# A change to a kernel

A Trainium2 kernel in Tile. Each change is traced through the code before it is run; then its result is given, and at the end why.

## The inputs

From the reference program:

~~~python
D_MODEL = 1024
BATCH = 1
SEQ = 2048
DEPTH = 2
DEC_BATCH = 8
DEC_SEQ = 8
PAST_LEN = 1024
PAGE_SIZE = 128
N_EVEN = (DEPTH + 1) // 2
N_ODD = DEPTH // 2
POOL_WIDTH = D_MODEL // 2
POOL_WINDOWS = (2, 4, 8, 16)
POOL_GROUPS = len(POOL_WINDOWS)
POOL_GROUP_DIM = POOL_WIDTH // POOL_GROUPS
POOL_BUF = max(POOL_WINDOWS) - 1
DA_HEADS = 4
DA_QK_DIM = 64
DA_V_DIM = 2 * DA_QK_DIM
DA_WIDTH = DA_HEADS * DA_V_DIM
DA_QK_WIDTH = DA_HEADS * 2 * DA_QK_DIM
ROT_DIM = DA_QK_DIM // 4
ROPE_THETA = 500000.0
Q_BLOCK = 128
GLA_HEADS = 4
GLA_K_DIM = D_MODEL // 2 // GLA_HEADS
GLA_V_DIM = D_MODEL // GLA_HEADS
GLA_GATE_RANK = 16
GLA_TAU = 16.0
GLA_CHUNK = 64
EVEN_IN = 2 * POOL_WIDTH + 2 * DA_QK_WIDTH + 2 * DA_WIDTH
EVEN_SPLITS = (POOL_WIDTH, 2 * POOL_WIDTH, 2 * POOL_WIDTH + DA_QK_WIDTH,
               2 * POOL_WIDTH + 2 * DA_QK_WIDTH, 2 * POOL_WIDTH + 2 * DA_QK_WIDTH + DA_WIDTH)
EVEN_OUT_IN = POOL_WIDTH + DA_WIDTH
ODD_OUT_IN = GLA_HEADS * GLA_V_DIM
def setup_inputs(seed: int = 0) -> dict:
    key = jax.random.key(seed)
    ks = jax.random.split(key, 24)
    def nrm(k, shape, scale=1.0):
        return jax.random.normal(k, shape, jnp.float32) * scale
    n_pages = PAST_LEN // PAGE_SIZE
    n_used = DEC_BATCH * n_pages
    n_pool = n_used + max(1, n_used // 4)
    page_table = jax.random.permutation(ks[0], n_pool)[:n_used].reshape(DEC_BATCH, n_pages).astype(jnp.int32)
    return {
        'x_prompt': nrm(ks[1], (BATCH, SEQ, D_MODEL)),
        'x_sample': nrm(ks[2], (DEC_BATCH, DEC_SEQ, D_MODEL)),
        'cache_k': nrm(ks[3], (n_pool, N_EVEN, PAGE_SIZE, DA_HEADS, 2 * DA_QK_DIM)),
        'cache_v': nrm(ks[4], (n_pool, N_EVEN, PAGE_SIZE, DA_HEADS, DA_V_DIM)),
        'state_pool': nrm(ks[5], (DEC_BATCH, N_EVEN, POOL_BUF, POOL_WIDTH)),
        'state_gla': nrm(ks[6], (DEC_BATCH, N_ODD, GLA_HEADS, GLA_K_DIM, GLA_V_DIM)),
        'page_table': page_table,
        'w_in_even': nrm(ks[7], (N_EVEN, D_MODEL, EVEN_IN), D_MODEL ** -0.5),
        'w_pool_lin': nrm(ks[8], (N_EVEN, POOL_GROUPS, POOL_GROUP_DIM, POOL_GROUP_DIM), POOL_GROUP_DIM ** -0.5),
        'pool_scale': 1.0 + nrm(ks[9], (N_EVEN, POOL_WIDTH), 0.1),
        'diff_lambda_params': nrm(ks[10], (N_EVEN, 4, DA_QK_DIM), 0.1),
        'subln_w': 1.0 + nrm(ks[11], (N_EVEN, DA_V_DIM), 0.1),
        'w_out_even': nrm(ks[12], (N_EVEN, EVEN_OUT_IN, D_MODEL), EVEN_OUT_IN ** -0.5 * DN_BETA),
        'w_in_odd': nrm(ks[13], (N_ODD, D_MODEL, ODD_IN), D_MODEL ** -0.5),
        'w_gate_a': nrm(ks[14], (N_ODD, D_MODEL, GLA_GATE_RANK), D_MODEL ** -0.5),
        'w_gate_b': nrm(ks[15], (N_ODD, GLA_GATE_RANK, GLA_HEADS * GLA_K_DIM), GLA_GATE_RANK ** -0.5),
        'b_gate': nrm(ks[16], (N_ODD, GLA_HEADS * GLA_K_DIM), 0.1),
        'gla_norm_w': 1.0 + nrm(ks[17], (N_ODD, GLA_V_DIM), 0.1),
        'w_out_odd': nrm(ks[18], (N_ODD, ODD_OUT_IN, D_MODEL), ODD_OUT_IN ** -0.5 * DN_BETA),
        'ln_g': 1.0 + nrm(ks[19], (DEPTH, D_MODEL), 0.1),
        'ln_b': nrm(ks[20], (DEPTH, D_MODEL), 0.1),
    }
def setup_inputs(seed=0):
    import zlib
    import numpy as np
    out = dict(_drawn_inputs(seed))
    spreads = {}
    factors = {'pool_scale': 3.263, 'diff_lambda_params': 3.005, 'subln_w': 3.006, 'gla_norm_w': 2.932}
    for name, (base, spread) in spreads.items():
        noise = np.random.default_rng([zlib.crc32(name.encode()), seed]).standard_normal(out[name].shape)
        drawn = base * np.exp(spread * noise) if base else spread * noise
        out[name] = jnp.asarray(drawn.astype(out[name].dtype))
    for name, factor in factors.items():
        out[name] = (out[name] * factor).astype(out[name].dtype)
    return out
~~~

## The kernel

This version passes the check below. Parts that the changes do not touch are left out, as marked.

~~~python
import math
from contextlib import ExitStack
import numpy as np
import concourse.bacc as bacc
import concourse.bass as bass
import concourse.tile as tile
from concourse import bass_utils, mybir
from concourse.masks import make_identity
F32 = mybir.dt.float32
F32R = mybir.dt.float32r
BF16 = mybir.dt.bfloat16
I32 = mybir.dt.int32
U8 = mybir.dt.uint8
AF = mybir.ActivationFunctionType
ALU = mybir.AluOpType
AX = mybir.AxisListType
PSUM = bass.MemoryType.PSUM
DRAM = bass.MemoryType.DRAM
NP = 2048
# ... lines 20 to 22 left out
TT = [(128 * i, 128) for i in range(16)] + [(2048, 64)]
# ... lines 24 to 27 left out
QK_SCALE = 64 ** -0.5
LAM_INIT = 0.8 - 0.6 * math.exp(-0.3 * 0)
def split(nc, raw, hi, lo, eng="act", lo_eng=None):
    if eng == "act":
        h = nc.scalar.activation(hi, raw, AF.Copy)
    elif eng == "pool":
        h = nc.gpsimd.tensor_scalar(out=hi, in0=raw, scalar1=1.0, scalar2=1.0, op0=ALU.mult, op1=ALU.mult)
    else:
        h = nc.vector.tensor_copy(hi, raw)
    return h, (lo_eng or nc.vector).tensor_tensor(out=lo, in0=raw, in1=hi, op=ALU.subtract)
def mm3(nc, ps, lh, ll, rh, rl, n, first=True, last=True, **kw):
    for k in range(n):
        nc.tensor.matmul(ps, lh(k), rh(k), start=(first and k == 0), stop=False, **kw)
        nc.tensor.matmul(ps, lh(k), rl(k), start=False, stop=False, **kw)
        nc.tensor.matmul(ps, ll(k), rh(k), start=False, stop=(last and k == n - 1), **kw)
def mm2(nc, ps, lhl, rh, rl, n, first=True, last=True):
    for k in range(n):
        nc.tensor.matmul(ps, lhl(k), rh(k), start=(first and k == 0), stop=False)
        nc.tensor.matmul(ps, lhl(k), rl(k), start=False, stop=(last and k == n - 1))
def join(nc, out, tmp, p):
    nc.scalar.activation(tmp, p[64:128], AF.Copy)
    nc.vector.tensor_tensor(out=out, in0=p[0:64], in1=tmp, op=ALU.add)
class XSplit:
    def __init__(self, tc, pools, raws, src, pre):
        self.tc, self.pools, self.raws, self.src, self.pre = tc, pools, raws, src, pre
        self.hi, self.lo = {}, {}
    def place(self, c, pool=None):
        pool = pool or self.pools[c]
        for z, part in (("h", self.hi), ("l", self.lo)):
            part[c] = pool.tile([128, 8, CH[c][1]], F32R, name=f"{self.pre}{z}{c}")
    def load(self, c, pool=None, before=None):
        nc = self.tc.nc
        t0, n = CH[c]
        if c not in self.hi:
            self.place(c, pool)
        h, l = self.hi[c], self.lo[c]
        for k in range(0, 8, 2):
            if before:
                before(k)
            raw = self.raws[(k // 2) % len(self.raws)]
            r = raw.tile([128, 2, n], F32, tag="raw", name=f"{self.pre}r{c}_{k}")
            load = nc.sync.dma_start(r, self.src[k:k + 2, :, t0:t0 + n].rearrange("k p t -> p k t"))
            split(nc, r, h[:, k:k + 2, :], l[:, k:k + 2, :], "act" if k % 4 or before else "dve")
        return load
    def tok(self, t0, n):
        for c, (c0, cn) in enumerate(CH):
            if c0 <= t0 < c0 + cn:
                o = t0 - c0
                return (lambda k: self.hi[c][:, k, o:o + n]), (lambda k: self.lo[c][:, k, o:o + n])
    def both(self, t, t0, n):
        c, o = next((c, t0 - c0) for c, (c0, cn) in enumerate(CH) if c0 <= t0 < c0 + cn)
        self.tc.nc.vector.tensor_copy(t[:, :, 0:n], self.hi[c][:, :, o:o + n])
        self.tc.nc.vector.tensor_copy(t[:, :, n:2 * n], self.lo[c][:, :, o:o + n])
# ... lines 81 to 84 left out
    def tile(self, shape, dt, name, **_):
        t = self.pool.tile([128, 1024], F32, tag=self.tag, name=name)
        t = (t if dt == F32 else t.bitcast(dt))[:, :math.prod(shape[1:])]
        return t if len(shape) == 2 else t.rearrange("p (a b) -> p a b", a=shape[1])
def places(wp):
    def f(i):
        return tuple(wp.tile([128, 1024], F32R, tag=f"w{z}", name=f"w{z}{i}") for z in "hl")
    return f
PARTS = {1: ("a11", "b11"), 2: ("a12", "b21"), 3: ("s4", "b22"), 4: ("a22", "t4"), 5: ("s1", "t1"), 6: ("s2", "t2"),
         7: ("s3", "t3")}
ORDER = (1, 2, 6, 7, 4, 5, 3)
FIRST = {1: "p", 2: "q", 5: "r"}
CHAIN = {1: "p", 6: "p", 7: "p", 4: "p", 2: "q", 5: "r", 3: "r"}
PIECE = 12 * 228.0
class XParts:
    def __init__(self, tc, src, slot, pre):
        self.tc, self.src, self.slot, self.pre = tc, src, slot, pre
        self.room, self.hi, self.lo = {}, {}, {}
    def fetch(self, h, x, k, for_, queue):
        r = self.slot(f"{self.pre}{for_}{x}r{h}_{k}", 512)
# ... lines 105 to 114 stand in the diff
            return self.hi[x][:, k, :], self.lo[x][:, k, :]
        for k in range(4):
            if x[0] == "s":
                ah, al = part("a11", k)
            if x[0] == "a":
                r = self.fetch(h, x, k, "", queue)
            else:
                r = self.slot(f"{self.pre}{x}r{h}_{k}", 512)
                if x == "s4":
                    (bh, bl), (sh, sl) = part("a12", k), part("s2", k)
                    two(r, bh, ALU.subtract, sh)
                    two(r, r, ALU.subtract, sl)
                    two(r, r, ALU.add, bl)
                elif x == "s3":
                    two(r, ah, ALU.subtract, self.fetch(h, "a21", k, x, queue))
                    two(r, r, ALU.add, al)
                else:
                    two(r, self.fetch(h, "a21", k, x, queue), ALU.add, self.fetch(h, "a22", k, x, queue))
                    if x == "s2":
                        two(r, r, ALU.subtract, ah)
                        two(r, r, ALU.subtract, al)
            self.last = split(nc, r, hl[0][:, k, :], hl[1][:, k, :])
            yield
def fast(nc, X, w, fm, bank, qbank, room, sink, order=ORDER, scale=lambda j: 1.0, side=None):
# ... lines 139 to 143 left out
    def mul(m, j, wm, k):
        p, a = ps[CHAIN[m], j], PARTS[m][0]
        js = slice(128 * j, 128 * j + 128)
        xs = [(lambda _, z=z: z[a][:, k, :] if fm else z[a][:, k, js]) for z in (X.hi, X.lo)]
        ws = [(lambda _, z=z: wm[z](k)[:, js] if fm else wm[z](k)) for z in range(2)]
        l, r = (ws, xs) if fm else (xs, ws)
        mm3(nc, p, *l, *r, 1, first=(m in FIRST and k == 0), last=(k == 3), skip_group_check=True)
    def done(m, j):
        p = ps[CHAIN[m], j]
        if m in (1, 6, 7):
            t[m, j] = room({1: "t", 6: "u", 7: "v"}[m], j)
# ... lines 155 to 157 left out
        else:
            o = t[{2: 1, 5: 7, 3: 6}[m], j]
            if m == 2 and scale(j) != 1.0:
                nc.vector.scalar_tensor_tensor(out=o, in0=p, scalar=scale(j), in1=o, op0=ALU.mult, op1=ALU.add)
            else:
                nc.vector.tensor_tensor(out=o, in0=p, in1=o, op=ALU.add)
            sink({2: "11", 5: "22", 3: "12"}[m], j, o)
    for m in order:
        wm = w(PARTS[m][1])
        if side:
            side(m, wm, True)
# ... lines 169 to 177 left out
        if side:
            side(m, wm, False)
def plain(nc, X, w, bank, room, sink, scale):
    for f in "12":
        ps = {(z, j): bank(z, j, f) for z in "12" for j in range(4)}
        for i in "12":
            wm = w("b" + i + f)
            for u in (0, 2):
                first = f + i == "11" and u == 0
                for ks in ((0,), (1,)) if first else ((u, u + 1),):
                    for z in "12":
                        a = "a" + z + i
                        for j in range(4):
                            js = slice(128 * j, 128 * j + 128)
                            for k in ks:
                                mm3(nc, ps[z, j], lambda _: wm[0](k)[:, js], lambda _: wm[1](k)[:, js],
                                    lambda _: X.hi[a][:, k, :], lambda _: X.lo[a][:, k, :], 1,
                                    first=(i == "1" and k == 0), last=(i == "2" and k == 3), skip_group_check=True)
                            if i == "2" and u:
                                p = ps[z, j]
                                if (z + f, j > 0) != ("21", True):
                                    p = room({"11": "t", "12": "v", "21": "g", "22": "u"}[z + f], j)
# ... lines 200 to 203 left out
class SampleSide:
    def __init__(self, nc, x, qbank, place, slot, done, name):
        self.__dict__.update(locals())
    def mul(self, p, k0, wm, first):
        for k in range(4):
            for z in range(2):
                self.nc.tensor.matmul(p, self.x[:, k0 + k, :], wm[z](k), start=(first and k + z == 0),
# ... lines 211 to 215 left out
    def __call__(self, m, wm, before):
        if (m, before) == (1, False):
            self.p = self.qbank(f"{self.name}x")
            self.mul(self.p, 0, wm, True)
            self.e = self.place(f"{self.name}e")
# ... lines 221 to 227 left out
        elif (m, before) == (3, True):
            self.mul(self.p, 4, wm, False)
            self.nc.vector.tensor_tensor(out=self.e, in0=self.p, in1=self.e, op=ALU.add)
            self.done(1, self.sum(self.e, 1))
def differences(nc, b11, b12, b21, b22):
    nc.vector.tensor_tensor(out=b11, in0=b12, in1=b11, op=ALU.subtract)
    nc.vector.tensor_tensor(out=b12, in0=b22, in1=b12, op=ALU.subtract)
    nc.vector.tensor_tensor(out=b22, in0=b22, in1=b11, op=ALU.subtract)
    nc.vector.tensor_tensor(out=b21, in0=b21, in1=b22, op=ALU.subtract)
    return {"t2": b22, "t3": b12, "t4": b21, "t1": b11}
QUARTERS = ("b11", "b12", "b21", "b22")
class WParts:
    def __init__(self, tc, dr, src, pre, groups=3):
        self.tc, self.src, self.pre = tc, src, pre
        self.t = [{x: dr.tile([128, 2048], F32, name=f"{pre}{x}{g}") for x in ("t1", "t2", "t3", "t4")}
                  for g in range(groups)]
    def at(self, g, x):
        return self.src[g, QUARTERS.index(x)] if x[0] == "b" else self.t[g][x]
    def loader(self, W, g):
        def w(x):
            return W.tm([self.at(g, x)[:, 1024 * u:1024 * u + 1024] for u in range(2)])
        return w
    def make_wide(self, tile, groups, x):
        nc = self.tc.nc
        for i, (g, c) in enumerate((g, c) for g in groups for c in range(0, 2048, 512)):
            b = tile(f"{self.pre}n{g}_{c}")
            with ExitStack() as after:
                for ins in x if i < 2 else ():
                    after.enter_context(self.tc.issue_after(ins.ins))
                (nc.scalar if i < 2 else nc.gpsimd).dma_start(
                    b, self.src[g, :, :, c:c + 512].rearrange("q p c -> p q c"))
# ... lines 259 to 262 left out
    def make(self, pool, groups, n=256):
        nc = self.tc.nc
        for g in groups:
            for c in range(0, 2048, n):
                b = []
                with self.tc.issue_after(self.last.ins):
                    for x in QUARTERS:
                        b.append(pool.tile([128, n], F32, tag=x, name=f"{self.pre}m{x}{g}_{c}"))
                        nc.gpsimd.dma_start(b[-1], self.at(g, x)[:, c:c + n])
                for x, v in differences(nc, *b).items():
                    nc.gpsimd.dma_start(self.t[g][x][:, c:c + n], v)
                yield
class Weights:
    def __init__(self, tc, raw, place, i=0, **kw):
# ... lines 277 to 292 stand in the diff
        return self.cut(*self.unit(src))
    def cut(self, h, l):
        return (lambda k: h[:, 128 * k:128 * k + 128]), (lambda k: l[:, 128 * k:128 * k + 128])
    def tm(self, srcs):
        return self.two([self.unit(s) for s in srcs])
    def two(self, u):
        return ((lambda k: u[k // 2][0][:, 512 * (k % 2):512 * (k % 2) + 512]),
                (lambda k: u[k // 2][1][:, 512 * (k % 2):512 * (k % 2) + 512]))
def layers(tc, d):
    nc = tc.nc
    rw = dict(reuse_waits="tile")
    right, fill_banks, odd = ExitStack(), ExitStack(), ExitStack()
    dr = odd.enter_context(tc.tile_pool(name="parts", bufs=1, space=DRAM))
    with ExitStack() as left:
        raw = left.enter_context(tc.tile_pool(name="p0raw", bufs=2))
        wp = left.enter_context(tc.tile_pool(name="p0w", bufs=3))
        few = ExitStack()
        ev = few.enter_context(tc.tile_pool(name="p0e", bufs=7))
        W = Weights(tc, raw, places(wp))
        W.hi_act = True
        def slot(name, n=528, dt=F32):
            return ev.tile([128, 544], dt, tag="g", name=name)[:, :n]
        psf = fill_banks.enter_context(tc.tile_pool(name="apsf", bufs=2, space=PSUM, side="right", **rw))
        for m, j in project_even(tc, d, dr, W, slot, psf):
            if (m, j) == (7, 3):
                keep = odd.enter_context(tc.tile_pool(name="keep", bufs=2, side="right", **rw))
                A = Attention(tc, d, right, psf, keep)
                A.load_k(0, 0)
                A.minus_lambda()
                A.load_q(0, 0)
            elif (m, j) == (5, 3):
                A.room_weights()
                units = A.units([0], [1])
# ... lines 326 to 339 stand in the diff
        wp = left.enter_context(tc.tile_pool(name="aow", bufs=4, **rw))
        op = left.enter_context(tc.tile_pool(name="ao", bufs=2, **rw))
        sm = left.enter_context(tc.tile_pool(name="aosm", bufs=4, **rw))
        A.mixp = op
        O = Odd(tc, d, odd, keep, A.ident)
        def last():
            yield from A.units([2, 3], [])
            O.first_weights()
            yield from A.drain()
            A.over = True
        fill = out_attention(tc, d, A, wp, op, sm)
        weave(last(), fill, 2 * HEAD_COST, 17 * (8 * 640 + 1320.0), drain=False)
        right.close()
        O.start()
        for _ in fill:
# ... lines 355 to 358 left out
def project_even(tc, d, dr, W, slot, psf):
    nc = tc.nc
    xr, banks = ExitStack(), ExitStack()
    with ExitStack() as own:
        def room(*names, **kw):
            for x in names:
                c = xr if kw else ExitStack()
                closing[x] = c
                X.room[x] = c.enter_context(tc.tile_pool(name=f"p0{x}", bufs=1, **kw))
        X = XParts(tc, d["xT"], slot, "x")
        P = WParts(tc, dr, d["w0_q"], "p")
        closing = {}
        pad = xr.enter_context(tc.tile_pool(name="p0pad", bufs=1, side="right"))
        psc = pad.tile([128, TOP // 4], F32, name="psc")
        room("s3", "s2", "a12", "a11", side="right")
        tu = own.enter_context(tc.tile_pool(name="p0t", bufs=4))
        cst = own.enter_context(tc.tile_pool(name="p0c", bufs=1))
        comb = own.enter_context(tc.tile_pool(name="p0m", bufs=1))
        room("s4", "s1", "a22")
# ... lines 378 to 391 left out
        def place(z, j):
            return tu.tile([128, 528 if z in "tg" else 512], F32, tag=z, name=f"{z}{j}")
        def place512(z, j):
            return place(z, j)[:, :512]
        a = {x: X.make(0, x, nc.sync, {"a21": "s1"}.get(x)) for x in ("a11", "a21", "a12", "a22")}
        early = {}
        def rows(k, *xs):
            for x in xs:
                next(a[x])
        def unit(x, u, n=1):
            early.setdefault(x, []).append(W.unit(P.at(0, x)[:, 1024 * u:1024 * u + 1024], n=n,
                                                  between=lambda: rows(0, "a11", "a21")))
        unit("b11", 0, 2)
        rows(1, "a11", "a21")
        unit("b11", 1)
        for k in (2, 3):
            rows(k, "a11", "a21")
        unit("b21", 0)
        for k in range(4):
            rows(k, "a12", "a22")
        def first_weights(x):
            while len(early.setdefault(x, [])) < 2:
                unit(x, len(early[x]))
            return W.two(early.pop(x))
        def wide(name):
            wide.turn = 1 - wide.turn
            return X.room["s4"].tile([128, 4, 512], F32, tag="s4" + "hl"[wide.turn], name=name)
        wide.turn = 1
        def all_parts():
            yield from P.make_wide(wide, (1, 2), X.last)
            yield from P.make(comb, (0,))
# ... lines 423 to 428 left out
        def small():
# ... lines 430 to 434 left out
            split(nc, xr_s, x_s[:, :, :NS], x_s[:, :, NS:])
# ... lines 436 to 474 left out
        def turned(done):
            both = {}
            def f(z, o):
                later.append(lambda: rows(z, o))
            def rows(z, o):
                p = qbank(f"st{z}")
                for j in range(4):
                    nc.tensor.transpose(p[:, NS * j:NS * j + NS], o[:, 128 * j:128 * j + 128], ident[:NS, :NS])
                both[z] = slot(f"stt{z}", 4 * NS).rearrange("p (j t) -> p j t", j=4) if z else \
                    cst.tile([128, 4, NS], F32, tag="stt", name="stt0")
                nc.scalar.activation(both[z], p[:, :4 * NS].rearrange("p (j t) -> p j t", j=4), AF.Copy)
                if z:
                    done(both[0], both[1])
            return f
        def sample_queries_keys(a, b):
            rotate(4, NP, NS, a[:, 0, :], b[:, 0, :])
            for j in range(1, 4):
                e = slot(f"evs{j}", NS)
                nc.vector.tensor_scalar(out=e, in0=a[:, j, :], scalar1=QK_SCALE, scalar2=None, op0=ALU.mult)
                as_is("q", j, NP, NS, e)
                as_is("k", j, NP, NS, b[:, j, :])
        def windows(g, u, nd, name):
            a = u
            s = 1
            while s < WINDOWS[g]:
# ... lines 500 to 503 left out
                sl = (slice(None),) * (len(nd) - 1)
                lo = 2 * s - 1
                nc.vector.tensor_tensor(out=o[sl + (slice(lo, L),)], in0=a[sl + (slice(lo, L),)],
                                        in1=a[sl + (slice(lo - s, L - s),)], op=ALU.add)
# ... lines 508 to 510 left out
        def parted(g, c, n, dd):
            dh = slot(f"dh{g}_{c}", n, F32R)
            dl = slot(f"dl{g}_{c}", n, F32R)
            split(nc, dd, dh, dl)
            return dh, dl
        def linear_map(g, c, n, lin, dh, dl):
            p = qbank(f"pl{g}_{c}")[:, :n]
            mm3(nc, p, lambda k: lin[:, 0, g, :], lambda k: lin[:, 1, g, :], lambda k: dh, lambda k: dl, 1)
# ... lines 519 to 522 left out
        def pool_mix(g, c, ut, lin):
            w = WINDOWS[g]
            def windowed():
# ... lines 526 to 530 left out
                nc.vector.scalar_tensor_tensor(out=dd, in0=dd, scalar=1.0 / w, in1=ut[:, 15:527],
                                               op0=ALU.mult, op1=ALU.subtract)
                state["parts", g] = parted(g, c, 512, dd)
            def mapped():
                p = linear_map(g, c, 512, lin, *state.pop(("parts", g)))
                nc.scalar.activation(ut[:, 15:527], p, AF.Copy)
            later.append(windowed)
            if g:
                later.append(state.pop("mapped"))
            state["mapped"] = mapped
            if g == 3:
                later.append(state.pop("mapped"))
        def pooled(h, lin):
            def sink(which, j, ap):
                if which == "11":
# ... lines 546 to 552 left out
                    pool_mix(j, 2 * h, ut, lin)
                elif which == "21":
                    ut = state["g", j] = place("g", j)
# ... lines 556 to 561 left out
                    pool_mix(j, 2 * h + 1, ut, lin)
                else:
                    nc.scalar.activation(ap, ap, AF.Silu)
                    state[which, j] = ap
                    if which == "12":
                        for c, x, sg in ((2 * h + 1, "g", "22"), (2 * h, "t", "12")):
                            gated(j, 512 * c, 512, state.pop((x, j))[:, 15:527], state.pop((sg, j)))
            return sink
        def pool_place(z, j):
            t = place(z, j)
            if z != "t":
                return t
            state["t", j] = t
            return t[:, 15:527]
# ... lines 576 to 584 stand in the diff
                    dd = slot(f"dds{g}", NS)
                    nc.vector.scalar_tensor_tensor(out=dd.rearrange("p (n t) -> p n t", n=8), in0=a[:, :, 15:23],
                                                   scalar=1.0 / WINDOWS[g], in1=us[:, :, 15:23],
                                                   op0=ALU.mult, op1=ALU.subtract)
                    gated(g, NP, NS, linear_map(g, 4, NS, lin, *parted(g, 4, NS, dd)), sg[:, g, :])
            return f
        def linear():
            lin = cst.tile([128, 2, 4, 128], F32R, tag="lin", name="lin")
            lr = slot("lr", 512).rearrange("p (g e) -> p g e", g=4)
            with tc.issue_after(P.last.ins):
                nc.gpsimd.dma_start(lr, d["w_lin"].rearrange("g c e -> c g e"))
            split(nc, lr, lin[:, 0], lin[:, 1], "dve")
            return lin
        def gate_weights():
            gw = cst.tile([128, 2, 4, 128], F32, tag="lin", name="gw").rearrange("p z g e -> p (z g e)")[:, :512]
# ... lines 600 to 617 left out
        def sample_side(done, name):
            def place_(n):
                return cst.tile([128, 512], F32, tag="se", name=n)
            return SampleSide(nc, x_s, qbank, place_, slot, done, name)
        def run(gen, then=(), wait=4, every=2):
            then = iter(then)
            for i, _ in enumerate(gen):
                if later:
                    later.pop(0)()
                if i % every == 1:
                    next(parts, None)
                if i >= wait:
                    next(then, None)
        def make_all(h, *xs):
            for x in xs:
# ... lines 633 to 644 stand in the diff
                run(fast(nc, X, P.loader(W, 0), True, bank, qbank, place512, queries_keys(h),
                         scale=lambda j: QK_SCALE if j else 1.0, side=sample_side(turned(sample_queries_keys), "sa")))
            else:
# ... lines 648 to 654 stand in the diff
                    value(NP, NS, o) if z else gate(NP, NS, o, o, gw)
                run(fast(nc, X, P.loader(W, 2), False, bank, qbank, place512, gates_values(h, gw),
                         side=sample_side(sample_done, "sc")), next_parts())
                for _ in X.make(1, "s4", None):
                    pass
        while later:
            later.pop(0)()
        banks.close()
        pb = banks.enter_context(tc.tile_pool(name="p0pb", bufs=2, space=PSUM))
        with ExitStack() as two:
            pl = two.enter_context(tc.tile_pool(name="p0pq", bufs=2, space=PSUM))
            pa = pb
            turn[0] = 0
            def last_bank(name):
                return bank(name, (0, 0, 1, 1))
            gen = fast(nc, X, P.loader(W, 2), False, last_bank, qbank, place512, gates_values(1, gw))
# ... lines 671 to 673 left out
        for m, j in gen:
            if (m, j) == (7, 3):
                xr.close()
            elif (m, j) == (4, 3):
                closing["a22"].close()
                with tc.issue_after(state["silu"].ins):
                    nc.scalar.preload_act_table_set("natural_log_exp_and_others")
            elif (m, j) == (5, 3):
                closing["s1"].close()
            yield m, j
        closing["s4"].close()
        banks.close()
def weave(main, fill, total_main, total_fill, drain=True):
    m = f = 0.0
    for c in main:
        m += c
        while f * total_main < m * total_fill:
            x = next(fill, 1e9)
            if x is None:
                break
            f += x
    for x in fill if drain else ():
        assert x is not None
class Attention:
    def __init__(self, tc, d, ctx, psf, keep):
        nc = tc.nc
        self.tc, self.d, self.nc, self.keep = tc, d, nc, keep
        def pool(name, bufs, **kw):
            return ctx.enter_context(tc.tile_pool(name=name, bufs=bufs, reuse_waits="tile", **kw))
        self.pool, self.rp, self.late = pool, None, []
        self.raw = pool("araw", 1, side="right")
        cst = pool("acst", 1, side="right")
        self.sm = pool("asm", 4, side="right")
        self.big = pool("aq", 1, side="right")
        self.psc = pool("apsc", 2, space=PSUM, side="right")
# ... lines 709 to 717 left out
        nc.gpsimd.affine_select(out=self.mask, in_=self.mask, pattern=[[-1, 128]], compare_op=ALU.is_ge,
                                fill=-3.0e38, base=0, channel_multiplier=1)
    def minus_lambda(self):
        self.nlam = neg_lambda(self.tc, self.keep, self.sm, self.raw, self.d)
    def room_weights(self):
        self.e = [self.pool(f"ae{i}", 1, side="right") for i in range(4)]
    def room_values(self):
        self.ptp = self.pool("aptp", 1, space=PSUM)
        self.pso = self.pool("apso", 1, space=PSUM)
        self.vts = [self.pool("avt0", 1, side="right")]
        self.at = self.pool("aat", 3, side="right")
    def room_results(self):
        self.rp = self.pool("arp", 2, side="right")
        self.e.insert(0, self.pool("ae4", 1, side="right"))
        self.vts.append(self.pool("avt1", 1, side="right"))
        for x in self.late:
            self.load_gate(*x)
# ... lines 735 to 740 left out
    def load_kv(self, h, kc):
        self.load_k(h, kc)
        self.load_v(h, kc)
    def load_v(self, h, kc):
        if kc == 0:
            self.vt[h] = self.vts[h % 2].tile([128, 16, 128], F32, tag="vt", name=f"vt{h}")
        self.nc.sync.dma_start(self.vt[h][:, 4 * kc:4 * kc + 4, :],
                               self.d["v0"][512 * kc:512 * kc + 512, 128 * h:128 * h + 128]
                               .rearrange("(c p) e -> p c e", p=128))
    def load_k(self, h, kc):
# ... lines 751 to 753 left out
        ks = slice(512 * kc, 512 * kc + 512)
        r = self.keep.tile([128, 1024], F32, tag="raw", name=f"kr{h}_{kc}").rearrange("p (c k) -> p c k", c=2)
        for z in range(2):
            nc.sync.dma_start(r[64 * z:64 * z + 64], d["k0"][2 * h:2 * h + 2, :, ks].rearrange("m d t -> d m t"))
        first = h == 0 and kc == 0
        for c in range(2):
            hi = self.kst[h][c]
# ... lines 761 to 781 left out
    def scores(self, t, h):
# ... lines 783 to 793 left out
        for c in range(2):
# ... lines 795 to 827 left out
            if c == 1:
                s1, s2 = s[:, 0, 0:1], s[:, 1, 0:1]
                c2 = sm.tile([128, 2], F32, tag="c2", name=f"c2{t}_{h}", bufs=6)[:, 0:1]
                nc.vector.reciprocal(out=c2, in_=s2)
                nc.vector.scalar_tensor_tensor(out=c2, in0=s1, scalar=self.nlam, in1=c2, op0=ALU.mult, op1=ALU.mult)
                nc.vector.scalar_tensor_tensor(out=es[0][:, :nk], in0=es[1][:, :nk], scalar=c2, in1=es[0][:, :nk],
                                               op0=ALU.mult, op1=ALU.add)
                self.e.append(places[1])
                self.cur = (es[0], s1, places[0])
            yield 2 * min(npc, 2) * max(w, 256) / 2.4
    def pv(self, t, h, a, s1, place):
# ... lines 839 to 847 left out
        for k0 in range(0, n, 4):
# ... lines 849 to 860 left out
            if k0 + 4 >= n:
                self.e.append(place)
# ... lines 863 to 875 left out
        nc.gpsimd.tensor_scalar(out=s1q[:, q:q + 1], in0=s1, scalar1=1.0, scalar2=1.0, op0=ALU.mult, op1=ALU.mult)
# ... lines 877 to 885 left out
        if q == 1 and h < 2:
            rs = slice(128 * (t - 1), 128 * t + 128)
# ... lines 888 to 891 left out
    def units(self, heads, after):
        for t in range(16):
            for h in heads:
# ... lines 895 to 903 left out
                for c in self.scores(t, h):
                    yield c
                    c = next(old, None) if old else None
                    if c is not None:
                        yield c
                if old:
                    yield from old
                self.pend.append(self.pv(t, h, *self.cur))
    def drain(self):
        for p in self.pend:
            yield from p
        self.pend = []
HEAD_COST = 76000.0
def out_mm(nc, tile_, name, n, mh, ml, w, sink):
    for z in range(2):
        zs = slice(512 * z, 512 * z + 512)
        p = tile_(f"{name}_{z}")
        for k in range(4):
            if n == 128:
                mm3(nc, p, lambda _: mh[:, k, :n], lambda _: ml[:, k, :n],
                    lambda _: w[k][0][:, zs], lambda _: w[k][1][:, zs], 1, first=(k == 0), last=(k == 3))
            else:
                mm2(nc, p, lambda _: mh[:, k, :], lambda _: w[k][0][:, zs], lambda _: w[k][1][:, zs], 1,
                    first=(k == 0), last=(k == 3))
            if k < 3:
                yield 640
        sink(z, zs, p)
        yield 640
# ... lines 932 to 946 stand in the diff
        else:
            ml = mh[:, :, n:]
        split(nc, r, mh[:, :, :n], ml[:, :, :n], *(("act",) if i < 3 else ("pool", nc.gpsimd)))
        def sink(z, zs, p):
            nc.vector.scalar_tensor_tensor(out=x[z], in0=x[z], scalar=ALPHA, in1=p[:n], op0=ALU.mult, op1=ALU.add)
            if i == 16:
                nc.vector.tensor_tensor(out=x[z], in0=x[z], in1=p[n:], op=ALU.add)
            nc.gpsimd.dma_start(d["z0"][t0:t0 + n, zs], x[z])
        yield from out_mm(nc, A.fill_tile, f"zp{i}", n, mh, ml, w, sink)
def out_attention(tc, d, A, wp, op, sm):
    nc = tc.nc
    ident = A.ident
    W = Weights(tc, op, places(wp), 100, tag="oz", bufs=3)
    w = []
    for k in range(4):
        w.append(W.unit(d["w0_out"][4 + k]))
# ... lines 963 to 968 left out
    def load(i):
        t0, n = TT[i]
        c = 512 if i == 16 else 256
        mt = op.tile([128, 512], F32, tag="om", name=f"om{i}", bufs=4)
        nc.sync.dma_start(mt[:n, :c], d["mixa"][t0:t0 + n, :c])
        z = op.tile([128, 1024], F32, tag="oz", name=f"oz{i}", bufs=3)[:n]
        nc.sync.dma_start(z, d["z0"][t0:t0 + n, :])
        return mt, mt[:n, :c], z
    def tile_(i, mt, m, z):
        t0, n = TT[i]
        c = m.shape[1]
        tp = A.fill_tile(f"otp{i}")
        for k in range(4):
            src = m[:, 128 * k:128 * k + 128] if 128 * k < c else A.mix[i // 2, k][:, i % 2, :]
            nc.tensor.transpose(tp[:, 128 * k:128 * k + n], src, ident[:n, :n])
# ... lines 984 to 987 left out
        nc.vector.tensor_tensor(out=ml[:, :, :n], in0=tv, in1=mh[:, :, :n], op=ALU.subtract)
        yield 440
        ln = LayerNorm(tc, mt.bitcast(BF16)[:n], sm, z, 1.0, g[:n], b[:n], f"o0_{i}")
        yield from out_mm(nc, A.fill_tile, f"op{i}", n, mh, ml, w, ln.add)
        ln.finish(d["y0"][t0:t0 + n, :], i in (14, 15))
        zs[i] = z
    def turn(i):
        t0, n = TT[i]
        z = zs.pop(i)
        for q in range(2):
            tp = A.fill_tile(f"oyp{i}_{q}")
# ... lines 999 to 1006 left out
    ahead = load(order[0])
    for j, i in enumerate(order):
        while A.done < min((i | 1) + 1, 15) if i < 16 else not A.over:
            yield None
        now, ahead = ahead, load(order[j + 1]) if j < 16 else None
        yield from tile_(i, *now)
        if j:
            yield from turn(order[j - 1])
    yield from turn(order[-1])
class LayerNorm:
# ... lines 1017 to 1019 left out
    def add(self, i, cols, p):
        n = self.z.shape[0]
        if n < 128:
            nc = self.tc.nc
            nc.vector.scalar_tensor_tensor(out=self.z[:, cols], in0=self.z[:, cols], scalar=self.alpha, in1=p[n:],
                                           op0=ALU.mult, op1=ALU.add)
            nc.vector.scalar_tensor_tensor(out=self.z[:, cols], in0=self.z[:, cols], scalar=1.0, in1=p[:n],
                                           op0=ALU.mult, op1=ALU.add, accum_out=self.s[:, i:i + 1])
            return
        self.tc.nc.vector.scalar_tensor_tensor(out=self.z[:, cols], in0=self.z[:, cols], scalar=self.alpha, in1=p,
                                               op0=ALU.mult, op1=ALU.add, accum_out=self.s[:, i:i + 1])
    def finish(self, to, urgent=False):
        nc, z, s = self.tc.nc, self.z, self.s
        n = z.shape[0]
        nc.vector.tensor_scalar(out=s[:, 3:4], in0=s[:, 0:1], scalar1=s[:, 1:2], scalar2=-1.0 / 1024,
                                op0=ALU.add, op1=ALU.mult)
        nc.scalar.activation(self.junk, z, AF.Square, bias=s[:, 3:4], accum_out=s[:, 4:5])
        nc.vector.tensor_scalar(out=s[:, 5:6], in0=s[:, 4:5], scalar1=1.0 / 1024, scalar2=EPS, op0=ALU.mult, op1=ALU.add)
        rsqrt(self.tc, self.sm, s[:, 5:6], self.name)
        if urgent:
            for q in range(2):
                zs = slice(512 * q, 512 * q + 512)
                nc.vector.scalar_tensor_tensor(out=z[:, zs], in0=z[:, zs], scalar=s[:, 3:4], in1=self.g[:, zs],
                                               op0=ALU.add, op1=ALU.mult)
                nc.vector.scalar_tensor_tensor(out=z[:, zs], in0=z[:, zs], scalar=s[:, 5:6], in1=self.b[:, zs],
                                               op0=ALU.mult, op1=ALU.add)
# ... lines 1046 to 1053 left out
class Odd:
    def __init__(self, tc, d, ctx, keep, ident):
        self.tc, self.d, self.ctx, self.ident = tc, d, ctx, ident
        self.raw = Ring(keep, "raw")
        self.place = lambda i: (lambda t: (t[:, :1024], t[:, 1024:]))(
            keep.tile([128, 2048], F32R, tag=f"kst{i % 2}", name=f"wk{i}"))
        self.W = Weights(tc, self.raw, self.place, 200)
    def pool(self, ctx, name, bufs, **kw):
        return ctx.enter_context(self.tc.tile_pool(name=name, bufs=bufs, reuse_waits="tile", **kw))
# ... lines 1063 to 1068 left out
        self.X = XSplit(self.tc, {}, [self.raw, self.raw, rq], self.d["y0T"], "y")
# ... lines 1070 to 1074 left out
    def run(self):
# ... lines 1076 to 1083 left out
        def slot(name, n=512, dt=F32):
            return ev.tile([128, 512], dt, tag="g", name=name)[:, :n]
# ... lines 1086 to 1090 left out
        W = Weights(tc, self.raw, places(gw), 300)
# ... lines 1092 to 1106 left out
        W.place = self.place
# ... lines 1108 to 1117 left out
def project_odd(tc, d, O, cst, xp, slot, ident, steep):
    nc = tc.nc
    raw, W, X, ps = O.raw, O.W, O.X, O.ps
# ... lines 1121 to 1123 left out
    def fm_pair(ws, b, chunks=range(5)):
        for c in chunks:
            t0, n = CH[c]
            for j in range(2):
                p = ps.tile([128, 512], F32, tag="mm", name=f"qm{b}_{c}_{j}")[:, :n]
                for k in range(0, 8, 2):
                    mm3(nc, p, lambda i: ws[j][0](k + i), lambda i: ws[j][1](k + i),
                        lambda i: X.hi[c][:, k + i, :], lambda i: X.lo[c][:, k + i, :], 2,
                        first=(k == 0), last=(k == 6))
# ... lines 1133 to 1145 left out
    gr = raw.tile([128, 1024], F32, tag="raw", name="gar")[:, :128].rearrange("p (k r) -> p k r", k=8)
# ... lines 1147 to 1149 left out
    for i in range(3):
        hi = ga[:, :, 32 * i:32 * i + 16]
        nc.vector.tensor_copy(hi, gr)
        nc.vector.tensor_tensor(out=ga[:, :, 32 * i + 16:32 * i + 32], in0=gr, in1=hi, op=ALU.subtract)
    br = raw.tile([128, 1024], F32, tag="raw", name="gbr")[:, :512]
# ... lines 1155 to 1167 left out
        for c, (t0, n) in enumerate(CH):
# ... lines 1169 to 1205 left out
        for _ in pair:
# ... lines 1207 to 1209 left out
    def tokens(g, wh, wl, nw, tiles):
        cs = slice(512 * (g % 2), 512 * (g % 2) + 512)
        for group in tiles:
            p = {i: ps.tile([128, 512], F32, tag="mm", name=f"vt{g}_{i}") for i in group}
            for k in range(0, 8, 2):
                for i in group:
                    if i < 16:
                        xh, xl = X.tok(*TT[i])
                        mm3(nc, p[i], lambda j: xh(k + j), lambda j: xl(k + j), lambda j: wh(k + j),
                            lambda j: wl(k + j), 2, first=(k == 0), last=(k == 6))
                    else:
                        mm2(nc, p[i], lambda j: x_s(k + j), lambda j: wh(k + j), lambda j: wl(k + j), 2,
                            first=(k == 0), last=(k == 6))
# ... lines 1223 to 1244 left out
        for _ in tokens(g, wh, wl, nw, [[i] for i in range(12 if g == 3 else 17)]):
# ... lines 1246 to 1256 left out
        for i, (t0, n) in enumerate(TT):
# ... lines 1258 to 1284 left out
class Gla:
    first = ("cb1", "k1", "q1")
# ... lines 1287 to 1298 left out
        mi = raw.tile([128, 1024], I32, tag="raw", name="gmi")[:, :256]
# ... lines 1300 to 1310 left out
    def load(self, i, keys):
        nc, d = self.tc.nc, self.d
        t0, n = TT[i]
        r = self.R.setdefault(i, {})
        for key in keys:
            if key in self.first:
                r[key] = self.get(key)[:, :4 * n].rearrange("p (h t) -> p h t", h=4)
                nc.sync.dma_start(r[key], d[key][:, :, t0:t0 + n].rearrange("h p t -> p h t"))
            elif key == "att":
                r[key] = self.get("atts" if i == 16 else "att")
                nc.sync.dma_start(r[key], d["att1"][i, :n, :, :n])
            else:
                r[key] = self.get(key) if key == "v1" else self.io.tile([128, 1024], F32, tag=key, name=f"g{key}{i}")[:n]
                nc.sync.dma_start(r[key], d[key][t0:t0 + n, :])
# ... lines 1325 to 1374 left out
    def run_in(self, ctx, fast):
        tc, d, ident, w, R, load = self.tc, self.d, self.ident, self.w, self.R, self.load
# ... lines 1377 to 1379 left out
        def pool(name, bufs, **kw):
            return ctx.enter_context(tc.tile_pool(name=u + name, bufs=bufs, **rw, **kw))
# ... lines 1382 to 1391 left out
        first = self.first if fast else self.first + ("att",)
# ... lines 1393 to 1531 left out
        def out(i, r):
# ... lines 1533 to 1535 left out
            for a in range(2):
# ... lines 1537 to 1540 left out
                ml.append(wk.tile([128, 4, 128], F32R, tag="ml", name=f"gml{i}_{a}", bufs=3) if i < 16 else t[:, :, n:])
                for k in range(4):
                    src = m[:, 512 * a + 128 * k:512 * a + 128 * k + 128] if i < 16 else \
# ... lines 1544 to 1573 left out
        side = samples(R[16])
        for _ in prepare(0):
            pass
        def fill(i):
# ... lines 1578 to 1597 left out
        for _ in side:
            pass
        for _ in out(16, R[16]):
            pass
        for _ in out(15, R[15]):
# ... lines 1603 to 1646 left out
        live = None
# ... lines 1648 to 1696 left out
        at = pool.tile([128, 2, 512], F32, tag="sat", name=f"sat{n}", bufs=1)
# ... lines 1698 to 1765 left out
    live = c < 2
# ... lines 1767 to 1881 left out
def build(nc, arrays):
# ... lines 1883 to 1887 left out
    with tile.TileContext(nc, schedule_with_timeline_sim=True) as tc:
        with tc.tile_pool(name="scratch", bufs=1, space=DRAM) as dr:
# ... lines 1890 to 1908 left out
~~~

## The check

Each version is built for the chip and then run in the instruction-level simulator with its race detector on. The run must end, and the outputs must be finite and agree with the reference within bounds. A version can fail by a data race, a semaphore race, a deadlock, NaN or inf, wrong values, a read of memory that it has not written, or a refusal by the build. The simulator fills memory that was never written with NaN and refuses most reads of bytes that still belong to an earlier tile. Tile gives a tile its slot at its first write; tiles of one tag take their slots in the order in which the code first writes them, while other ready work may be reordered; a deadlock over slots is found when the kernel is built. The race detector takes semaphore waits and drains, with what follows from them, as order. Queue order serves between TensorE's matmuls and transposes, except in the row-tile case below; on another engine it does not order a compute instruction's write after an earlier compute instruction's read, whatever the distance. It also counts as data races, when nothing orders them, two engines on one PSUM bank and 32-partition quadrant, reads included; two matmuls from different row tiles of one tiling mode into one bank and quadrant; and two Pool instructions in which different Q7 cores both read or both write the same 16 partitions, the cores being counted from each operand's start partition. A wait on an engine's compute instruction covers its earlier compute instructions. Most reads of SBUF or PSUM bytes last written under another tensor's name are refused, padding included.

## Change 1, to the kernel above

~~~diff
--- before.py
+++ after.py
@@ -105,10 +105,27 @@
         t0 = 1024 * h + 512 * (x[1] == "2")
         self.last_load = queue.dma_start(r, self.src[k + 4 * (x[2] == "2"), :, t0:t0 + 512])
         return r
+    def sums(self, h):
+        nc = self.tc.nc
+        for x, y, op, z in (("s3", "a11", ALU.subtract, "a21"), ("s1", "a21", ALU.add, "a22"),
+                            ("s2", "s1", ALU.subtract, "a11"), ("s4", "a12", ALU.subtract, "s2")):
+            if x == "s1":
+                self.hi[x], self.lo[x] = self.hi["a21"], self.lo["a21"]
+            else:
+                self.hi[x], self.lo[x] = self.new(h, x)
+            for k in range(4):
+                (yh, yl), (zh, zl), (xh, xl) = ((self.hi[a][:, k, :], self.lo[a][:, k, :]) for a in (y, z, x))
+                r = self.slot(f"{self.pre}{x}r{h}_{k}", 512)
+                for i, o, j in ((yh, op, zh), (r, op, zl), (r, ALU.add, yl)):
+                    nc.vector.tensor_tensor(out=r, in0=i, in1=j, op=o)
+                split(nc, r, xh, xl)
+                yield x, k
+    def new(self, h, x, place=None):
+        return [self.room[place or x].tile([128, 4, 512], F32R, tag=(place or x) + z, name=f"{self.pre}{x}{z}{h}")
+                for z in "hl"]
     def make(self, h, x, queue, place=None):
         nc = self.tc.nc
-        self.hi[x], self.lo[x] = hl = [self.room[place or x].tile([128, 4, 512], F32R, tag=(place or x) + z,
-                                                                name=f"{self.pre}{x}{z}{h}") for z in "hl"]
+        self.hi[x], self.lo[x] = hl = self.new(h, x, place)
         def two(o, x, op, y):
             nc.vector.tensor_tensor(out=o, in0=x, in1=y, op=op)
         def part(x, k):
@@ -277,16 +294,18 @@
         self.tc, self.raw, self.place, self.i = tc, raw, place, i
         self.kw = kw or dict(tag="raw")
         self.hi_act = False
-    def unit(self, src, lo_eng=None, n=1, between=None):
+    def unit(self, src, lo_eng=None, n=1, between=None, r=None):
         nc = self.tc.nc
         self.i += 1
-        r = self.raw.tile([128, 1024], F32, name=f"wr{self.i}", **self.kw)
+        if not r:
+            w = self.raw.tile([128, 1024], F32, name=f"wr{self.i}", **self.kw)
+            r = [w[:, 1024 // n * i:1024 // n * (i + 1)] for i in range(n)]
         h, l = self.place(self.i)
-        for i in range(n):
-            s = slice(1024 // n * i, 1024 // n * (i + 1))
-            nc.sync.dma_start(r[:, s], src[:, s])
-            split(nc, r[:, s], h[:, s], l[:, s], "act" if self.i % 2 or self.hi_act else "dve", lo_eng)
-            if i < n - 1:
+        for i, x in enumerate(r):
+            s = slice(1024 // len(r) * i, 1024 // len(r) * (i + 1))
+            nc.sync.dma_start(x, src[:, s])
+            split(nc, x, h[:, s], l[:, s], "act" if self.i % 2 or self.hi_act else "dve", lo_eng)
+            if between and i < n - 1:
                 between()
         return h, l
     def fm(self, src):
@@ -326,14 +345,16 @@
             elif m == 3 and j % 2:
                 next(units)
         A.room_values()
-        A.load_v(0, 0)
-        A.room_results()
         few.close()
         ev = left.enter_context(tc.tile_pool(name="p0e2", bufs=10, **rw))
         wp = [wp] * 3 + [left.enter_context(tc.tile_pool(name="p0w4", bufs=1))]
         W.place = lambda i: places(wp.pop())(i)
         W.hi_act = False
-        weave(units, out_pool(tc, d, A, W, slot), HEAD_COST, 17 * 8 * 640)
+        fill = out_pool(tc, d, A, W, slot)
+        next(fill)
+        A.load_v(0, 0)
+        A.room_results()
+        weave(units, fill, HEAD_COST, 17 * 8 * 640)
     with tc.tile_pool(name="as", bufs=2, **rw) as sp:
         weave(A.units([1], [2, 3]), Sample(tc, d, sp, A).gen(), HEAD_COST, 8 * 10300.0)
     with ExitStack() as left:
@@ -576,9 +597,10 @@
         def sample_pool(lin):
             def f(u, sg):
                 nc.scalar.activation(sg, sg, AF.Silu)
-                for g in range(4):
-                    us = slot(f"us{g}", 184).rearrange("p (n t) -> p n t", n=8)
+                past = [slot(f"us{g}", 184).rearrange("p (n t) -> p n t", n=8) for g in range(4)]
+                for g, us in enumerate(past):
                     nc.gpsimd.dma_start(us[:, :, 0:15], d["state_pool"][g])
+                for g, us in enumerate(past):
                     nc.vector.tensor_copy(us[:, :, 15:23], u[:, g, :].rearrange("p (n t) -> p n t", n=8))
                     nc.gpsimd.dma_start(d["newpool_s"][g], us[:, :, 8:23])
                     a = windows(g, us, (128, 8, 23), "s")
@@ -633,12 +655,12 @@
                 yield from X.make(h, x, nc.gpsimd)
         def next_parts():
             yield from make_all(1, *(PARTS[m][0] for m in ORDER[:-1]))
-        lin = None
+        lin, sums = None, X.sums(0)
         def first_parts():
             nonlocal lin
             small()
             lin = linear()
-            yield from make_all(0, "s2", "s3")
+            yield from sums
         for h in range(2):
             if h:
                 lin = linear()
@@ -648,7 +670,7 @@
                 run(plain(nc, X, first_weights, plain_bank, place512, queries_keys(h),
                           lambda j: QK_SCALE if j else 1.0), first_parts(), wait=16, every=4)
             run(fast(nc, X, P.loader(W, 1), True, bank, qbank, pool_place, pooled(h, lin),
-                     side=sample_side(turned(sample_pool(lin)), "sb") if h else None), () if h else make_all(0, "s1", "s4"))
+                     side=sample_side(turned(sample_pool(lin)), "sb") if h else None), () if h else sums)
             gw = gate_weights()
             if h == 0:
                 def sample_done(z, o):
@@ -932,15 +954,20 @@
 def out_pool(tc, d, A, W, slot):
     nc = tc.nc
     w = []
-    for k in range(4):
-        w.append(W.unit(d["w0_out"][k]))
-        yield 100
-    for i, (t0, n) in enumerate(TT):
+    def load(i):
+        t0, n = TT[i]
         r = slot(f"zr{i}", 512).rearrange("p (g t) -> p g t", g=4)[:, :, :n]
         nc.sync.dma_start(r, d["mixp"][:, :, t0:t0 + n].rearrange("g p t -> p g t"))
         x = [slot(f"zx{i}_{z}", 512)[:n] for z in range(2)]
         for z in range(2):
             nc.sync.dma_start(x[z], d["x"][t0:t0 + n, 512 * z:512 * z + 512])
+        return r, x
+    first = load(0)
+    for k in range(4):
+        w.append(W.unit(d["w0_out"][k], r=[slot(f"wr{k}_{z}", 512) for z in range(2)] if k > 1 else None))
+    yield 0
+    for i, (t0, n) in enumerate(TT):
+        r, x = load(i) if i else first
         mh = slot(f"zh{i}", 512, F32R).rearrange("p (g t) -> p g t", g=4)
         if i < 16:
             ml = slot(f"zl{i}", 512, F32R).rearrange("p (g t) -> p g t", g=4)
~~~

### Trace

1. The hunks in order.
   - `XParts.sums` is new: s3, s1, s2 and s4 for one half, 4 steps each, 16 yields. s1 takes a21's tiles; the others come from `new`, with tags such as `s4h`/`s4l` in rooms of `bufs=1`.
   - `make` takes its tiles through `new`.
   - `Weights.unit` may receive its raw pieces as a list `r`.
   - `layers` starts `out_pool` up to its first yield before `A.load_v(0, 0)` and `A.room_results()`.
   - `sample_pool` takes four `us` slots (tag `g`, 7 bufs) and loads them first.
   - `first_parts` runs `yield from sums`; the W1 pass of half 0 gets the same `sums`.
   - `out_pool` loads tile 0 first, then the weights, two of them through `slot`.

2. Algebra of `sums`. For s3, r = a11h - a21h, then - a21l, then + a11l, so a11 - a21. s1 = a21 + a22, s2 = s1 - a11, s4 = a12 - s2, as the old branches give. In s1, r is complete before `split` writes xh and xl, so writing in place is safe inside one step. All operands are SBUF [128, 512], and VectorE and ScalarE may access them. The arithmetic closes.

3. `unit`. With n=2 the pieces are columns 0:512 and 512:1024, as before. With n=1 there is one piece and `between` is never called. With `r` from slots, two [128, 512] pieces cover s = 0:512 and 512:1024. `between` is None there and is tested. Each piece is loaded, then split, under its own name. No fault.

4. `out_pool` start. `slot` reads `ev`, which is already the 10-buffer pool. `load(0)` takes 3 slots and k = 2, 3 take 4 more: 7 of 10, and the four raw ones end at their splits. `places(wp.pop())` is called four times for four entries. `weave` receives an iterator already past `yield 0`. No cycle appears.

5. `sample_pool`. Held at g=0: `stt1` and us0 to us3, which is 5; the one window step makes 6 and `dds0` makes 7. Then us0 and the window tile are finished, and `dh`, `dl` bring the count back to 7. At g=1 there are stt1, three us and two window tiles, 6. Seven buffers suffice on these lines; the insides of `gated` are left out.

6. When do the steps of `sums` run? `run` calls `next(then)` once per yield for i >= 16. Step 0 runs at i=16 after `small` and `linear`. s3 takes 16..19, s1 20..23, s2 24..27, s4 28..31, provided `plain` yields that often. The yield of `plain` is in left-out lines. The old `first_parts` had 8 steps that the following pass needs, so at least 24 yields exist. A yield per output gives only 16 and one per z gives 18. A yield per j gives 40 for f=1 and 32 for f=2, 72 in all. Its first 16 are the two single-k rounds, which is what `wait=16` names.

7. Does s1 overwrite a21 too early? `plain` reads `X.hi["a21"]` for z=2, i=1 in both f. With 72 yields, the f=2 reads fall among 40..55. s1 is traced at 20..23 into the same tiles, `self.hi[x], self.lo[x] = self.hi["a21"], self.lo["a21"]`. A later read then legitimately depends on the newer write, so f=2 multiplies a21 + a22 where a21 is meant. Those results would be finite and wrong if the kernel ran. The old order made s1 only in the W1 pass, after `plain` had ended.

8. Who else uses the tiles that s4 now takes early? `wide` returns `X.room["s4"].tile(..., tag="s4" + "hl"[wide.turn])`, in the same room and under the same tags with one buffer each. `make_wide` covers groups 1 and 2 with c = 0, 512, 1024, 1536, so 8 wide tiles: h, l, h, l, h, l, h, l. In `plain`, `every=4` and `if i % every == 1: next(parts, None)` advance it at i = 1, 5, 9, 13, 17, 21, 25, 29. With one yield per wide tile (the end of `make_wide` is left out), seven exist by i=25. The eighth, group 2 at c=1536 under `s4l`, comes at i=29.

9. Middle and last trips against each other. At i=28 `self.new(0, "s4")` takes `s4h` and `s4l`, after wides 7 and 6; these release once their differences are stored. At i=28..31 s4 is written. At i=29 wide 8 asks for `s4l`, which s4's low tile holds with its first write earlier in code order. Formerly s4 was made in the W1 pass, at i=8..11, when the 8 wide tiles were long finished.

10. When is s4's low tile released? After its last reader of half 0: product 3 of the W1 pass and product 3 of the W2 pass. W2 uses `P.loader(W, 2)`. Product 6 needs t2 of group 2, product 5 t1, and product 3 continues chain r that 5 opens. The second unit of each covers columns 1024:2048, so columns 1536:2048 come from wide 8. Wide 8 waits for the slot, the slot waits for W2's product 3, and that product's chain waits for t1 from wide 8. The cycle closes through slots and data and holds whichever ready work is taken first.

11. Can something break the cycle? A generator advanced once before `run` would place wide 8 at i=25, ahead of s4. Lines 423 to 428, where `parts` is created, are left out; no printed line advances it. In that case step 7 still leaves wrong values. `yield from sums` also means that dropping `first_parts` closes `sums`; with 72 yields all 16 steps have run, so that does not bite.

12. Weighing. Two faults come from running all of `sums` inside `plain`: a21 replaced before its second use, and s4 occupying the room that the wide tiles still borrow. The slot cycle is found while building, before any value is computed, so it ranks first on the printed counts. Wrong values are the runner-up should the left-out lines start `parts` earlier. The forecast is a deadlock over slots at build.

Verdict before the run: it deadlocks (chance of passing: 6 in 100).

### Result

The version deadlocked.

~~~text
DeadlockException: Deadlock detected!
Tile pn2_1536_784 (needed by I-785, InstDMACopy from kernel.py::274) is waiting for a slot of tag 's4l' of pool 'p0s4' (bufs=1); all of that tag's slots are held by xs4l0_765.
Tile xs2h1_2053 (needed by I-2063, InstActivation from kernel.py::32) is waiting for a slot of tag 's2h' of pool 'p0s2' (bufs=1); all of that tag's slots are held by xs2h0_668.
If the tiles on a line above must be live at the same time, raise bufs= for their tag or give some of them another tag.
  line 1923, in kernel: build(nc, arrays)
  line 1915, in build: with tile.TileContext(nc, schedule_with_timeline_sim=True) as tc:
~~~

## Trying a fix

Steps 9 and 10 found it: `pn2_1536` is wide 8, `xs4l0` the early s4 in `s4l`; the `xs2h1`/`xs2h0` line likely follows from the stall. Only s3 may run inside `plain`; s1 and s2 must follow it, curing step 7, with s4 left to W1.

~~~diff
--- before.py
+++ after.py
@@ -661,5 +661,6 @@
             small()
             lin = linear()
-            yield from sums
+            for _ in range(4):
+                yield next(sums)
         for h in range(2):
             if h:
@@ -670,4 +671,6 @@
                 run(plain(nc, X, first_weights, plain_bank, place512, queries_keys(h),
                           lambda j: QK_SCALE if j else 1.0), first_parts(), wait=16, every=4)
+                for _ in range(8):
+                    next(sums)
             run(fast(nc, X, P.loader(W, 1), True, bank, qbank, pool_place, pooled(h, lin),
                      side=sample_side(turned(sample_pool(lin)), "sb") if h else None), () if h else sums)
~~~

Four steps make s3 inside `plain`, eight make s1 and s2 after its last read of a21, and four remain for s4 in W1 at i=4..7, behind all eight wide tiles and ahead of product 3. Each step takes one `g` slot and frees it. The risks are the left-out yields and a fault hidden by the first, such as the seven slots in `sample_pool`; a pass is likely. Chance of passing: 82 in 100.

The patched version passed the check.

The run confirms that the patch cures the fault for the check; the patched version was not run on a chip. It gives up interleaving s1 and s2 with `plain`. The cause's "s1 and s2 must follow it" is too strong: s1 has to follow only the last read of a21, which comes before the b22 products. No run tested the s1 move alone, and the i=4..7 order leans on left-out lines.

## Why change 1 failed

The deciding rule is the check's: tiles of one tag are first written in the order in which the code writes them; `bufs=1` stands in `room` and in the deadlock message. Before the change, s4 was made in the group 1 pass, at i=8..11, after the borrowed wide tiles were done, and s1 was also made there, after `plain` had finished with a21.

On a chip. The build stops while the instructions are being ordered, so no program exists and nothing reaches a chip.

The trace in hindsight. Steps 8 to 10 decided it. Step 6's "72 in all" does not follow and is likely false: one yield per two `j` gives 20 + 16 = 36, which also meets "at least 24", and the yield line is left out. The message's numbers fit it: from `xs4l0_765` to `pn2_1536_784` there is room for one `g` slot, the five instructions of an s4 step and 12 matmuls, which is two `j`. On that count "Its first 16 are the two single-k rounds" becomes the first 8, and step 7's "40..55" becomes 20..27. Its fault stands on either count, since s1 at 20..23 is traced before some of those reads, but no run showed it alone. The result settles step 11's doubt: `parts` was not far enough ahead. Step 5 leaned on left-out lines.

To carry over. When a change moves work between interleaved generators, number each generator's steps on one count and check, for every tag that two of them share, that no tile waits for a slot whose release needs that tile's own data; here the borrower's last tile had to come before the owner's long-lived one. Check in-place reuse, here s1 in a21's tiles, against the last read on the same count.
